# A change to a kernel

A Trainium2 kernel in raw Bass. Each change is traced through the code before it is run; then its result is given, and at the end why.

## The inputs

From the reference program:

~~~python
D_MODEL = 1024
BATCH = 1
SEQ = 512
DEPTH = 2
HEAD_DIM = 64
EPS = 1e-6
N_BRANCH = 3
CONV_WIDTH = D_MODEL
CONV_KERNEL = 31
RET_HEADS = 4
RET_QK_DIM = D_MODEL // RET_HEADS
RET_V_DIM = 2 * RET_QK_DIM
RET_CHUNK = 128
RET_THETA = 10000.0
ATTN_HEADS = D_MODEL // HEAD_DIM
ATTN_KV_HEADS = 4
ATTN_WINDOW = 128
ATTN_BLOCK = 128
ROPE_THETA = 500000.0
ROPE_DIM = HEAD_DIM // 4
IN_SPLITS = (
    2 * CONV_WIDTH,
    CONV_WIDTH,
    RET_HEADS * RET_QK_DIM,
    RET_HEADS * RET_QK_DIM,
    RET_HEADS * RET_V_DIM,
    RET_HEADS * RET_V_DIM,
    ATTN_HEADS * HEAD_DIM,
    ATTN_KV_HEADS * HEAD_DIM,
    ATTN_KV_HEADS * HEAD_DIM,
    ATTN_HEADS * HEAD_DIM,
    N_BRANCH * D_MODEL,
)
IN_WIDTH = sum(IN_SPLITS)
DEPTH_2 = 1
CHUNK = 64
GM_BLOCK = 128
GM_GROUP_DIM = 128
GM_WIDTH = D_MODEL
GM_GROUPS = GM_WIDTH // GM_GROUP_DIM
HG_DK = 128
HG_DV = 128
HG_HEADS = D_MODEL // 128
HG_KWIDTH = HG_HEADS * HG_DK
HG_WIDTH = HG_HEADS * HG_DV
HG_CHUNK = 16
def setup_inputs(seed=0):
    out = dict(first_inputs(seed))
    for name, value in second_inputs(seed + 1).items():
        if name != "x":
            out[name + "_2"] = value
    return out
def setup_inputs(seed=0):
    import zlib
    import numpy as np
    out = dict(_drawn_inputs(seed))
    spreads = {}
    factors = {'conv_b': 3.066,
     'conv_ln_g': 5.144,
     'conv_ln_b': 5.909,
     'q_norm_g': 8.0,
     'k_norm_g': 8.0,
     'attn_sink': 8.0}
    for name, (base, spread) in spreads.items():
        noise = np.random.default_rng([zlib.crc32(name.encode()), seed]).standard_normal(out[name].shape)
        drawn = base * np.exp(spread * noise) if base else spread * noise
        out[name] = __import__('jax').numpy.asarray(drawn.astype(out[name].dtype))
    for name, factor in factors.items():
        out[name] = (out[name] * factor).astype(out[name].dtype)
    return out
~~~

## The kernel

This version passes the check below. Parts that the changes do not touch are left out, as marked.

~~~python
import concourse.bass as bass
from concourse import mybir
from contextlib import ExitStack
P = 128
T = 512
PRIMED = 1
D = 1024
NT = D // P
DEPTH = 2
TAPS = 31
PAD = TAPS // 2
PARTNER = [r + 8 if r < 8 else r - 8 if r < 16 else r for r in range(32)]
# ... lines 13 to 28 left out
LAYER_GROUPS = 39
# ... lines 30 to 32 left out
BLOCK_G = DEPTH * LAYER_GROUPS
BLOCK_U = DEPTH * LAYER_USES
HG, GM_V, HG_OUT, GM_U, GM_OUT, MIX_OUT, PLE = (0, 8, 10, 14, 16, 20, 22)
# ... lines 36 to 44 left out
B_LN0, B_IN, B_GM, B_LB, B_OG, B_LN1, B_LN2, B_PLE = 0, 16, 80, 96, 112, 120, 136, 152
# ... lines 46 to 48 left out
def build(nc, ins, out, xsave):
    f32, f32r, i16, i32 = mybir.dt.float32, mybir.dt.float32r, mybir.dt.int16, mybir.dt.int32
    A = mybir.ActivationFunctionType
# ... lines 52 to 54 left out
    with ctx:
# ... lines 56 to 82 left out
        gem = ctx.enter_context(nc.psum_tensor("gem", [P, 4, T], f32))
# ... lines 84 to 95 left out
        QK, OT, ST, SG, TT, VF = (tiles(U_A, 4), tiles(U_B, 4), tiles(U_C, 4), tiles(U_SG, 4),
# ... lines 97 to 109 left out
        PB = [[U[:, U_T:U_T + T], U[:, U_T + T:U_T + 2 * T]],
              [U[:, U_T + 8 * P:U_T + 11 * P], U[:, U_T + 11 * P:U_T + 14 * P]],
              [U[:, U_T + 14 * P:U_T + 17 * P], U[:, U_T + 17 * P:U_T + 20 * P]]]
        PT = [[U[:, U_C + 2 * T:U_C + 3 * T], U[:, U_C + 3 * T:U_C + 4 * T]],
              [U[:, U_VT + 3 * T:U_VT + 3 * T + 3 * P], U[:, U_VF + T:U_VF + T + 3 * P]],
              [U[:, U_DT:U_DT + 3 * P], U[:, U_DT + 3 * P:U_DT + 6 * P]]]
        TH = U[:, U_VT + 2 * T:U_VT + 3 * T]
        ZT = part[:, :]
        MG, XN = tiles(U_A, 8), tiles(U_C, 8)
        DS = U[:, U_T:U_T + T]
        DSQ, VAR = U[:, U_VF:U_VF + T], U[:, U_VF + T:U_VF + 2 * T]
        F1, F2, BC, EB, ENB, E3, QS, KD = (U[:, n * T:(n + 1) * T] for n in range(8))
        KE, QD, VFH, SMK = (U[:, n * T:(n + 1) * T] for n in (8, 9, 10, 13))
        KT, VTK = tiles(11 * T, 4, P), tiles(12 * T, 4, P)
        KES, QDS = (dict(zip(SEGMENTS, [first] + [U[:, n * T:(n + 1) * T] for n in rest]))
                    for first, rest in ((KE, (14, 16, 18)), (QD, (15, 17, 19))))
        SS = tiles(20 * T, 3, P)
        at, DEC, KF, QF = 21 * T, {}, {}, {}
        for w in SEGMENTS:
            DEC[w], KF[w], QF[w] = (U[:, a:a + T // w] for a in range(at, at + 3 * T // w, T // w))
            at += 3 * T // w
        OH, OSQ, HT = (U[:, n * T:(n + 1) * T] for n in (22, 23, 24))
        VG = XC = tiles(0, 8)
        MG2 = PL = tiles(U_C, 8)
        SGB = tiles(U_SG, 4)
        GW = U[:, U_SG + 1024:U_SG + 2048].rearrange("p (a b) -> p a b", a=NT)
        GB = U[:, U_T + 1024:U_T + 2048].rearrange("p (a b) -> p a b", a=NT)
        VNT = tiles(U_VF, 2)
        GW2 = tiles(U_SG + 1024, 2)
        NEGLG, NSK, DW = sm[:, 0:8], sm[:, 8:24], sm[:, 24:56]
        EPS, EPS5, ONE = sm[:, 56:57], sm[:, 57:58], sm[:, 58:59]
        MX, DEN = sm[:, 59:63], sm[:, 63:67]
        NM, RSUM, ES = ([sm[:, c:c + 4], sm[:, c + 4:c + 8]] for c in (67, 83, 91))
        REC = [sm[:, c:c + 4] for c in (99, 103, 107)]
        VS, VM = sm[:, 67:71], sm[:, 71:75]
        EPS64 = rsq[:, 64:65]
        LB, OML, NBF, LBT = lbs[:, 0:8], lbs[:, 8:16], lbs[:, 16:24], lbs[:, 24:40]
        def key_parts(L, pr):
            return tuple(t[:, 6 + pr, :] for t in Z[L])
        def query_parts(L, p):
            return tuple(t[:, (p + 4) % 6, :] for t in Z[L])
        def mean_parts(n):
            if n == 1:
                return SUMS
            return tuple(t[:, 7, :] for t in (H if n == 0 else Z)[DEPTH])
        def sem(name):
            return ctx.enter_context(nc.semaphore(name))
        raw_in = [sem(f"raw_in{i}") for i in range(2)]
        hi_done, lo_done, slab_done = sem("hi_done"), sem("lo_done"), sem("slab_done")
        evac = [sem(f"evac{b}") for b in range(4)]
        const_in, x_in, x_out, tab_in, vec_in = (sem(n) for n in ("const_in", "x_in", "x_out", "tab_in", "vec_in"))
        x_first = [sem(f"x_first{i}") for i in range(4)]
        gm_in, gb_in, p_in, out_done = (sem(n) for n in ("gm_in", "gb_in", "p_in", "out_done"))
        consts, passed = sem("consts"), sem("passed")
        sq_ready, sq_added, sq_sum, ssq, rstd = (sem(n) for n in ("sq_ready", "sq_added", "sq_sum", "ssq", "rstd"))
        ln_part, ln_mean, ln_cent, ln_rest, ln_off, ln_dsq, ln_var, ln_mul, ln_hi, ln_out = (sem(n) for n in (
            "ln_part", "ln_mean", "ln_cent", "ln_rest", "ln_off", "ln_dsq", "ln_var", "ln_mul", "ln_hi", "ln_out"))
        ds_ready, far_ready = sem("ds_ready"), sem("far_ready")
# ... lines 168 to 174 stand in the diff
        qk_high, qk_ready, v_mean, v_high, st_mul, st_high = (sem(n) for n in (
            "qk_high", "qk_ready", "v_mean", "v_high", "st_mul", "st_high"))
        vt_done, vt_ready = sem("vt_done"), sem("vt_ready")
        pv_done, o_ready, conv_done = sem("pv_done"), sem("o_ready"), sem("conv_done")
        osq, ossq, ovar, orstd = (sem(n) for n in ("osq", "ossq", "ovar", "orstd"))
        k_high, k_ready, x_high, x_ready = sem("k_high"), sem("k_ready"), sem("x_high"), sem("x_ready")
        a_sq, a_low, a_ssq, a_rs, a_kn, a_rope = (sem(n) for n in (
            "a_sq", "a_low", "a_ssq", "a_rs", "a_kn", "a_rope"))
        s_done, m_ready, p_exp, r_ready, p_ready0, p_ready1 = (sem(n) for n in (
            "s_done", "m_ready", "p_exp", "r_ready", "p_ready0", "p_ready1"))
        t_done, t_ready, ao_done, ao_read, th_ready = (sem(n) for n in (
            "t_done", "t_ready", "ao_done", "ao_read", "th_ready"))
        csum, cmean, cssq, cvar, crstd, cn, cs = (sem(n) for n in (
            "csum", "cmean", "cssq", "cvar", "crstd", "cn", "cs"))
        lb_arg, lb_exp, lb_ready = (sem(n) for n in ("lb_arg", "lb_exp", "lb_ready"))
        f_ready, lf_ready, scan_done, gap_ready, eb_ready, gap_exp, ke_ready, qd_ready = (sem(n) for n in (
            "f_ready", "lf_ready", "scan_done", "gap_ready", "eb_ready", "gap_exp", "ke_ready", "qd_ready"))
        klev_ready, lev_ready = sem("klev_ready"), sem("lev_ready")
        hg_t, hg_tr, hg_sc, hg_sel, hg_p, hg_up, hg_inter = (sem(n) for n in (
            "hg_t", "hg_tr", "hg_sc", "hg_sel", "hg_p", "hg_up", "hg_inter"))
        hg_osq, hg_var, hg_rstd = sem("hg_osq"), sem("hg_var"), sem("hg_rstd")
        ones_ready = sem("ones_ready")
        merged_in, merged_hi = sem("merged_in"), sem("merged_hi")
        vn_ready, vn_t, vnt_ready, gm_done, gm_read = (sem(n) for n in (
            "vn_ready", "vn_t", "vnt_ready", "gm_done", "gm_read"))
        sg_used = sem("sg_used")
        block = ctx.enter_context(nc.Block())
        def apart(eng):
            eng.sem_inc(passed, 1)
        @block.sync
        def _(sp):
            W = ins["slabs"]
            sp.dma_start(raw[:, 0, :], W[0]).then_inc(raw_in[0], 16)
            for i in range(4):
                sp.dma_start(XN[:, 2 * i:2 * i + 2, :], ins["x"][:, 2 * i:2 * i + 2, :]).then_inc(x_first[i], 16)
            sp.dma_start(raw[:, 1, :], W[1]).then_inc(raw_in[1], 16)
            with sp.Fori(1, N_SLABS // 2) as g:
                for s in range(2):
                    sp.wait_ge(lo_done, g * 2 + (s - 1))
                    sp.dma_start(raw[:, s, :], W[g * 2 + s]).then_inc(raw_in[s], 16)
            for n, i in enumerate(LAST_ORDER):
                sp.wait_ge(out_ready, n + 1)
                sp.dma_start(out[i], yr[:, i, :]).then_inc(out_done, 16)
            sp.wait_ge(out_done, 16 * NT)
            sp.wait_ge(x_out, 16 * (DEPTH - 1))
        @block.gpsimd
        def _(pool):
            pool.memset(ones[:, :], 1.0).then_inc(consts, 1)
            pool.memset(EPS, RMS_EPS).then_inc(consts, 1)
            pool.memset(EPS5, LN_EPS).then_inc(consts, 1)
            pool.memset(ONE, 1.0).then_inc(consts, 1)
            pool.memset(EPS64, 64 * RMS_EPS).then_inc(consts, 1)
            pool.memset(cv[:, :, 0:PAD], 0.0).then_inc(consts, 1)
            pool.memset(cv[:, :, PAD + T:VW], 0.0).then_inc(consts, 1)
            def low(G, k):
                pool.wait_ge(hi_done, G * 4 + (k + 1))
                for h in range(2):
                    c = slice(h * NT * P // 2, (h + 1) * NT * P // 2)
# ... lines 233 to 240 left out
                last.then_inc(p_ready1, 1)
            def lows(a, b):
                while a % 4 and a < b:
                    low(a // 4, a % 4)
                    a += 1
                if a // 4 < b // 4:
                    with pool.Fori(a // 4, b // 4) as G:
                        for k in range(4):
                            low(G, k)
                for n in range(max(a, b // 4 * 4), b):
                    low(n // 4, n % 4)
            at = 0
            for L in range(DEPTH):
                first = (L * LAYER_GROUPS + ATT[0]) * 4 + 7
                clear = (L * LAYER_GROUPS + GLU[0]) * 4 + 8
                lows(at, clear)
                if L:
                    pool.wait_ge(z_ready, L * 40 + PRIMED)
                for h in range(2):
                    pool.memset(yr[:, 4 * h:4 * h + 4, :], 0.0).then_inc(yr_clear, 1)
                    low((clear + h) // 4, (clear + h) % 4)
                lows(clear + 2, first)
                for p in range(9):
                    if p:
                        probabilities(L, 3 * p - 1)
                    if p < 8:
                        low((first + p) // 4, (first + p) % 4)
                        probabilities(L, 3 * p + 1)
                at = first + 8
            lows(at, N_SLABS)
            pool.wait_ge(ds_ready, 1)
            for i in LAST_ORDER[3:]:
                pool.tensor_tensor(cv[:, i, 0:T], cv[:, i, 0:T], DS, O.add).then_inc(far_ready, 1)
        @block.tensor
        def _(pe):
            pe.sem_inc(slab_done, 1)
            pe.wait_ge(consts, 1)
            pe.wait_ge(ones_ready, 1)
            (hhi, hlo), (zhi, zlo) = H[DEPTH], Z[DEPTH]
            def gemm(G, k, outs, first=None):
                pe.wait_ge(lo_done, G * 4 + (k + 1))
                for bank, uses, terms in outs:
                    pe.wait_ge(evac[bank], uses + PRIMED)
                    for n, (r, hi, lo) in enumerate(terms):
                        if first is not None:
                            pe.wait_ge(first[0], first[1] + (n + 1))
                        wh = whi[:, k % 4, r * P:(r + 1) * P]
                        wl = wlo[:, k % 4, r * P:(r + 1) * P]
                        o = gem[:, bank, :]
                        pe.matmul(o, wh, hi, start=(n == 0), stop=False)
                        pe.matmul(o, wh, lo, start=False, stop=False)
                        mm = pe.matmul(o, wl, hi, start=False, stop=(n == len(terms) - 1))
                mm.then_inc(slab_done, 1)
            def forms(n):
                (hhi, hlo), (zhi, zlo) = H[n], Z[n]
                def full(G, k, uses, hi, lo, n=NT, first=None, k0=0):
                    gemm(G, k, [(k % 4, uses + (k - k0) // 4, [(r, hi[:, r, :], lo[:, r, :]) for r in range(n)])], first)
                def hslab(G, k, uses, first=None, k0=0):
# ... lines 299 to 308 stand in the diff
                            wh, wl = (w[:, k % 4, r * P:(r + 1) * P] for w in (whi, wlo))
                            o = gem[:, k % 4, :]
                            pe.matmul(o, wh, hhi[:, r, :], start=(r == 0), stop=False)
                            pe.matmul(o, wh, hlo[:, r, :], start=False, stop=False)
                            mm = pe.matmul(o, wl, hhi[:, r, :], start=False, stop=(r == NT - 1))
                            if r == NT - 1:
                                mm.then_inc(slab_done, 1)
                def half(G, k, uses, first=None):
                    gemm(G, k, [((2 * k + j) % 4, uses + (2 * k + j) // 4,
                                 [(4 * j + r, zhi[:, r, :], zlo[:, r, :]) for r in range(4)]) for j in range(2)], first)
                return hslab, zslab, abreast, half
            def square_sum(n, bank):
                pe.wait_ge(sq_sum, n + 1)
                pe.matmul(xp[:, bank, :], ones[:, :], TT[:, 2, :], start=True, stop=False)
                pe.wait_ge(sq_ready, 8 * n + 8)
                pe.matmul(xp[:, bank, :], ones[:, :], TT[:, 1, :], start=False, stop=True).then_inc(ssq, 1)
            def mean_sum(n):
                pe.wait_ge(ln_part, n + 1)
                hi, lo = mean_parts(n)
                pe.matmul(xp[:, 0, :], ones_r[:, :], hi, start=True, stop=False)
                pe.matmul(xp[:, 0, :], ones_r[:, :], lo, start=False, stop=True).then_inc(ln_mean, 1)
            def shifted_sums(n, last):
                pe.wait_ge(ln_rest, (0, None, 1, 2)[n] + 1)
                pe.matmul(xp[:, 1, :], ones[:, :], TT[:, 3, :], start=True, stop=False)
                pe.wait_ge(ln_cent, 8 * n + 8)
                pe.matmul(xp[:, 1, :], ones[:, :], last, start=False, stop=True).then_inc(ln_off, 1)
                pe.wait_ge(sq_sum, DEPTH + n + 1)
                pe.matmul(xp[:, 2, :], ones[:, :], TT[:, 2, :], start=True, stop=False)
                pe.wait_ge(sq_ready, 8 * (DEPTH + n) + 8)
                pe.matmul(xp[:, 2, :], ones[:, :], TT[:, 1, :], start=False, stop=True).then_inc(ssq, 1)
            def layer(L):
                g0, u0 = L * LAYER_GROUPS, L * LAYER_USES
                (hhi, hlo), (zhi, zlo) = H[L], Z[L]
                hslab, zslab, abreast, half = forms(L)
                def plain_rows(i, a, b, arriving=False):
                    k = i % 4
                    for r in range(a, b):
                        if arriving:
                            pe.wait_ge(h_ready, L * 16 + (r + 1))
                        if r == 0:
                            pe.wait_ge(lo_done, (g0 + GLU[0]) * 4 + (i + 1))
                            pe.wait_ge(evac[k], u0 + GLU[1] + i // 4 + PRIMED)
                        wh, wl = (w[:, k, r * P:(r + 1) * P] for w in (whi, wlo))
                        pe.matmul(gem[:, k, :], wh, zhi[:, r, :], start=(r == 0), stop=False)
                        pe.matmul(gem[:, k, :], wh, zlo[:, r, :], start=False, stop=False)
                        mm = pe.matmul(gem[:, k, :], wl, zhi[:, r, :], start=False, stop=(r == NT - 1))
                        if r == NT - 1:
                            mm.then_inc(slab_done, 1)
                if L:
                    for r in range(NT):
                        for i in range(3):
                            plain_rows(i, r, r + 1, arriving=(i == 0))
                        if r == 1:
                            square_sum(L, 0)
                else:
                    plain_rows(0, 0, 5, arriving=True)
                    plain_rows(1, 0, 5)
                    square_sum(L, 0)
# ... lines 367 to 378 left out
                def values(G, u):
                    for s in range(4):
# ... lines 381 to 393 left out
                        mm.then_inc(slab_done, 1)
# ... lines 395 to 486 left out
                def rows(k, a, b):
                    bank, use = (k, u) if k < 4 else (3, u + (k - 3))
                    for r in range(a, b):
# ... lines 490 to 497 left out
                        if r == NT - 1:
                            mm.then_inc(slab_done, 1)
                def qk(t):
# ... lines 501 to 513 left out
                    for n, cols in spans(c):
                        lo, hi = max(n - 1, 0), min(n + 2, 4)
                        for q, key, first, last in ((qh, kh, True, False), (ql, kh, False, False), (qh, kl, False, True)):
                            for hf in range(2):
                                d = slice(hf * 64, hf * 64 + 64)
                                mm = pe.matmul(scores_of(t, hf)[:, cols], q[d, n * P:(n + 1) * P],
                                               key[d, lo * P:hi * P], start=first, stop=last)
# ... lines 521 to 577 left out
                def gate_rows(k, a, b):
                    for r in range(a, b):
# ... lines 580 to 586 left out
                        if r == NT - 1:
                            mm.then_inc(slab_done, 1)
# ... lines 589 to 607 left out
                def branch_out(G, u, first=None):
                    hslab(G, 0, u)
                    zslab(G, 1, u, first)
# ... lines 611 to 631 left out
            hslab, zslab, abreast, half = forms(DEPTH)
            G, u = BLOCK_G + HG, BLOCK_U + HG
            abreast(G, range(3), u, 16 * DEPTH)
            hslab(G, 3, u)
            def head_products(p, G, u, cuts):
                def rows(a, b):
                    for n in range(a, b):
# ... lines 639 to 646 left out
                        if r == NT - 1:
                            mm.then_inc(slab_done, 1)
# ... lines 649 to 691 left out
                pe.matmul(xp[:, 2, :], ones[:, :], OSQ, start=True, stop=True).then_inc(hg_var, 1)
                rows(cuts[4], 32)
            head_products(0, BLOCK_G + 1, BLOCK_U + 1, (14, 16, 18, 23, 27))
            head_products(1, BLOCK_G + 2, BLOCK_U + 2, (0, 11, 15, 19, 24))
            head_products(2, BLOCK_G + 3, BLOCK_U + 3, (0, 9, 13, 17, 22))
            with pe.Fori(3, 7) as p:
                head_products(p, BLOCK_G + 1 + p, BLOCK_U + 1 + p, (0, 6, 11, 15, 20))
            Gv, uv = BLOCK_G + GM_V, BLOCK_U + GM_V
            head_products(7, Gv, uv, (0, 6, 11, 15, 23))
            for k in range(4, 8):
                hslab(Gv, k, uv)
            Go, uo = BLOCK_G + HG_OUT, BLOCK_U + HG_OUT
            def branch_out(G, u, first=None):
                hslab(G, 0, u)
                zslab(G, 1, u, first)
                hslab(G, 2, u)
                zslab(G, 3, u)
            Z0 = DEPTH * 40
            branch_out(Go, uo, (z_ready, Z0 + PRIMED))
            mean_sum(1)
            branch_out(Go + 1, uo + 1)
            branch_out(Go + 2, uo + 2)
            square_sum(DEPTH + 1, 2)
            branch_out(Go + 3, uo + 3)
            def spatial(i):
                pe.wait_ge(vnt_ready, i + 1)
                if i >= 2:
                    pe.wait_ge(gm_read, i - 1)
                for tb in range(4):
                    mm = pe.matmul(xp[:, 2 + i % 2, tb * P:(tb + 1) * P], VNT[:, i % 2, tb * P:(tb + 1) * P],
                                   GW[:, i, :], start=True, stop=True)
                mm.then_inc(gm_done, 1)
            for i in range(NT):
                hslab(BLOCK_G + GM_U, i, BLOCK_U + GM_U)
                pe.wait_ge(vn_ready, i + 1)
                for tb in range(4):
                    mm = pe.transpose(xp[:, i % 2, tb * P:(tb + 1) * P], VG[:, i, tb * P:(tb + 1) * P], ident[:, :])
                mm.then_inc(vn_t, 1)
                if i:
                    spatial(i - 1)
            spatial(7)
            with pe.Fori(0, 4) as it:
                branch_out(BLOCK_G + (it + GM_OUT), BLOCK_U + (it + GM_OUT), (z_ready, Z0 + 8 + PRIMED))
            merged = [(r, hhi[:, r, :], hlo[:, r, :]) for r in range(NT)]
            for i in range(NT):
                gemm(BLOCK_G + MIX_OUT + i // 4, i % 4, [(i % 4, BLOCK_U + MIX_OUT + i // 4, merged)],
                     (z_ready, Z0 + 16 + PRIMED) if i == 0 else None)
                if i == 2:
                    mean_sum(2)
            Gp, up = BLOCK_G + PLE, BLOCK_U + PLE
            for k in range(2):
                pe.wait_ge(lo_done, Gp * 4 + (k + 1))
                pe.wait_ge(h_ready, 16 * DEPTH + 10)
                for j in range(4):
                    pe.wait_ge(evac[j], up + k + PRIMED)
                    for r in range(2):
                        wh, wl = (w[:, k, (2 * j + r) * P:(2 * j + r + 1) * P] for w in (whi, wlo))
                        o = gem[:, j, :]
# ... lines 750 to 760 stand in the diff
            for n in FF_GROUPS:
                with pe.Fori(0, n // 2) as it:
                    for k in range(2, 6):
                        hslab(Gp + (it + (2 + m0 // 4)), k, up + (it + (4 + m0 // 4)), k0=2)
                m0 += 2 * n
                for i in range(NT):
                    zslab(Gp + (2 + m0 // 4) + i // 4, 2 + i % 4, up + (4 + m0 // 4) + i // 4,
                          (z_ready, z0 + PRIMED) if i == 0 else None, n, k0=2)
                    if z0 + n == Z0 + 24 + sum(FF_GROUPS) and i == 2:
                        mean_sum(3)
                m0, z0 = m0 + 8, z0 + n
            shifted_sums(3, cv[:, 7, 0:T])
        @block.scalar
        def _(act):
            for b in range(4):
                act.sem_inc(evac[b], 1)
            act.sem_inc(hg_rstd, 1)
            act.dma_start(vec[:, :], ins["vecs"][0]).then_inc(vec_in, 16)
            for n, (dst, name) in enumerate(((ident, "ident"), (blk64, "blk64"), (amask, "amask"),
                                             (dist, "dist"), (vec2, "vec2"))):
                act.dma_start(dst[:, :], ins[name]).then_inc(const_in, 16)
            act.dma_start(tab[:, :, :], ins["tab_ret"]).then_inc(tab_in, 16)
            def high(G, k, free=True):
                act.wait_ge(raw_in[k % 2], G * 32 + 16 * (k // 2 + 1))
                if free:
                    act.wait_ge(slab_done, G * 4 + (k - 3) + PRIMED)
                act.activation(whi[:, k % 4, :], raw[:, k % 2, :], A.Copy).then_inc(hi_done, 1)
            def tick(G, k):
                high(G, k + 3)
                act.wait_ge(slab_done, G * 4 + (k + 1) + PRIMED)
            def read(k, dst, func, bias=0.0, scale=1.0, bank=None):
                b = k % 4 if bank is None else bank
                act.activation(dst, gem[:, b, :], func, bias=bias, scale=scale).then_inc(evac[b], 1)
            def log_exp():
                act.preload_act_table_set("natural_log_exp_and_others")
            def inv_sqrt(dst, src, n, eps, count):
                act.activation(dst, src, A.Ln, bias=eps, scale=1.0 / n)
                act.drain()
                act.activation(dst, dst, A.Exp, scale=-0.5).then_inc(count, 1)
            def square(n, i, src):
                if i >= 3:
                    act.wait_ge(sq_added, 5 * n + (i - 2))
                act.activation(TT[:, i % 2 if i else 2, :], src, A.Square).then_inc(sq_ready, 1)
            def norm_root(n, eps):
                act.wait_ge(ssq, n + 1)
                inv_sqrt(RS, xp[:, 0 if n < DEPTH else 2, :], D, eps, rstd)
            def shifted_root(n):
                act.wait_ge(ln_off, (0, None, 1, 2)[n] + 1)
                act.activation(DSQ, xp[:, 1, :], A.Square, scale=1.0 / D).then_inc(ln_dsq, 1)
                if n == 3:
                    act.activation(DS, xp[:, 1, :], A.Copy, scale=-1.0 / D).then_inc(ds_ready, 1)
                act.wait_ge(ln_var, (0, None, 1, 2)[n] + 1)
                act.activation(RS, VAR, A.Ln, bias=EPS5)
                act.drain()
                act.activation(ROOT, RS, A.Exp, scale=-0.5).then_inc(rstd, 1)
            def centered(n, i, src):
                act.wait_ge(ln_cent, 8 * n + i + 1)
                square(DEPTH + n, i, src)
            def ln_high(n, i, src, gcol):
                act.wait_ge(ln_mul, (0, None, 8)[n] + i + 1)
                act.activation(H[DEPTH][0][:, i, :], src, A.Identity, bias=vec2[:, gcol + NT + i:gcol + NT + i + 1])\
                    .then_inc(ln_hi, 1)
# ... lines 823 to 825 left out
            def plain_high(L, i):
                act.activation(Z[L][0][:, i, :], XN[:, i, :], A.Copy, scale=vec[:, C_NORM + i:C_NORM + i + 1])\
# ... lines 828 to 830 left out
            act.activation(ones_r[:, :], ones[:, :], A.Copy).then_inc(ones_ready, 1)
# ... lines 832 to 842 left out
            def layer(L):
# ... lines 844 to 853 left out
                def normed_high(tiles):
                    for i in tiles:
                        act.wait_ge(n_made, L * 8 + i + 1)
                        act.activation(H[L][0][:, i, :], xp[:, 1 + i % 2, :], A.Copy).then_inc(n_hi, 1)
                def scaled_gate(k):
                    act.wait_ge(evac[k + 1], u0 + GLU[1] + PRIMED)
                    act.wait_ge(scaled, L * PLAIN + k + 1)
                    read(k, SG[:, k // 2, :], A.Sigmoid)
# ... lines 862 to 873 left out
                act.wait_ge(slab_done, G * 4 + 4 + PRIMED)
                with act.Fori(PLAIN // 4, 4) as it:
                    for k in range(4):
                        tick(g0 + (it + GLU[0]), k)
                        if k % 2 == 0:
                            act.wait_ge(evac[k + 1], u0 + (it + GLU[1]) + PRIMED)
                            read(k, SG[:, k // 2, :], A.Sigmoid)
# ... lines 881 to 885 left out
                def qk_highs(hd, r):
                    act.wait_ge(roped, L * 8 + hd * 2 + (r + 1))
                    act.activation(zhi[:, 4 + 2 * r:6 + 2 * r, :], xp[:, 2:4, :], A.Copy).then_inc(qk_high, 1)
                def values(G, hd):
# ... lines 890 to 893 left out
                    for tb in range(4):
                        if tb < 3:
                            act.wait_ge(v_done, L * 12 + hd * 3 + (tb + 1))
                        else:
                            act.wait_ge(slab_done, G * 4 + 8 + PRIMED)
                        act.activation(VT[:, tb, :], gem[:, tb, :], A.Copy, accum_out=VS[:, tb:tb + 1])\
# ... lines 900 to 905 left out
                def o_read(hd, v):
                    act.wait_ge(pv_done, L * 16 + hd * 4 + (v + 1))
                    act.activation(OT[:, v, :], xp[:, v % 2, :], A.Copy).then_inc(o_ready, 1)
                def gates(G, hd):
# ... lines 910 to 912 left out
                    for k in range(4):
# ... lines 914 to 918 left out
                        read(k, SG[:, k, :], A.Silu)
                        if k < 2:
                            act.wait_ge(st_mul, L * 8 + hd * 2 + (k + 1))
                            act.activation(zhi[:, 2 * k:2 * k + 2, :], xp[:, 2:4, :], A.Copy).then_inc(st_high, 1)
# ... lines 923 to 957 left out
                read(0, KA[:, 0, :], A.Copy)
                tick(G + 1, 1)
                read(1, KA[:, 1, :], A.Copy)
                tick(G + 1, 2)
                read(2, VF[:, 0, :], A.Copy)
# ... lines 963 to 965 left out
                read(3, VF[:, 1, :], A.Copy)
# ... lines 967 to 980 left out
                read(0, QR[0], A.Copy)
                if L == 0:
                    act.activation(blk64_r[:, :], blk64[:, :], A.Copy)
                a_square(0)
                for v in range(2):
                    act.wait_ge(vt_done, L * 2 + v + 1)
                    act.activation(VTA[:, :, v * P:(v + 1) * P],
                                   xp[:, 2 + v, :].rearrange("p (a b) -> p a b", a=4), A.Copy)\
                        .then_inc(vt_ready, 1)
                for k in range(1, 4):
                    tick(G + 2, k)
                    read(k, QR[k], A.Copy)
# ... lines 993 to 996 left out
                def keys_high(pr):
                    act.wait_ge(a_rope, L * 10 + pr + 1)
                    act.activation(key_parts(L, pr)[0], KA[:, pr, :], A.Copy).then_inc(k_high, 1)
                def queries_high(p):
                    act.wait_ge(a_rope, L * 10 + 3 + p)
                    act.activation(query_parts(L, p)[0], QR[p], A.Copy).then_inc(x_high, 1)
# ... lines 1003 to 1015 left out
                read(0, QR[4], A.Copy)
# ... lines 1017 to 1020 left out
                def turned_p(t):
# ... lines 1022 to 1024 left out
                    for hf in range(2):
                        act.wait_ge(t_done, L * 48 + t * 2 + hf + 1)
                        act.activation(PT[t % 3][hf][:, 0:w], xp[:, hf, 0:w], A.Copy).then_inc(t_ready, 1)
# ... lines 1028 to 1041 left out
                for k in range(1, 4):
# ... lines 1043 to 1046 left out
                    act.wait_ge(slab_done, G * 4 + (k + 1) + PRIMED)
                    read(k, QR[4 + k], A.Copy)
                    act.drain()
                    a_square(k + 6)
                for t in range(1, 27):
# ... lines 1052 to 1057 left out
                    if t % 3 == 2 and t < 24:
                        act.wait_ge(slab_done, G * 4 + (4 + p + 1) + PRIMED)
# ... lines 1060 to 1074 left out
                def att_gates(it, done=0):
                    for k in range(4):
                        if k >= done:
                            high(Ga + it, k + 3)
                        act.wait_ge(slab_done, (Ga + it) * 4 + (k + 1) + PRIMED)
                        if k < 2:
                            act.wait_ge(evac[k + 2], ua + it + PRIMED)
                            read(k, SG[:, k, :], A.Sigmoid, bias=vec[:, bass.ds(it * 2 + (C_BG + 16 + k), 1)])
                def gate_ticks(ph, base):
                    with act.Fori(0, 4) as it:
                        G, u = g0 + (it + ph[0]), u0 + (it + ph[1])
                        for k in range(4):
                            tick(G, k)
                            if k % 2 == 0:
                                act.wait_ge(evac[k + 1], u + PRIMED)
                                read(k, SG[:, k // 2, :], A.Sigmoid, bias=vec[:, bass.ds(it * 2 + (base + k // 2), 1)])
# ... lines 1091 to 1102 left out
                with act.Fori(0, 2) as it:
                    for k in range(4):
# ... lines 1105 to 1107 left out
                        read(k, SG[:, k, :], A.Silu)
# ... lines 1109 to 1116 left out
                with act.Fori(0, 2) as it:
                    for k in range(4):
                        tick(g0 + (it + RET_GATE[0]), k)
                        act.wait_ge(z_ready, L * 40 + 32 + it * 4 + PRIMED)
                        read(k, SG[:, k, :], A.Sigmoid, bias=vec[:, bass.ds(it * 4 + (C_BG + 8 + k), 1)])
# ... lines 1122 to 1140 left out
                if L < DEPTH - 1:
                    act.wait_ge(layer_done, L + 1 + PRIMED)
# ... lines 1143 to 1148 left out
            for i in range(NT):
                ln_high(0, i, XN[:, i, :], B_LN0)
# ... lines 1151 to 1156 left out
            def el_f(G, hd, first=False):
                act.preload_act_table(A.Sigmoid)
                if first:
                    act.wait_ge(slab_done, G * 4 + 1 + PRIMED)
# ... lines 1161 to 1165 left out
                read(0, F2, A.Sigmoid, bias=nbf, scale=-1.0)
# ... lines 1167 to 1169 left out
            def el_i(G, hd):
                tick(G, 1)
                read(1, VFH, A.Identity, bias=col(B_IN + 32, hd))
# ... lines 1173 to 1178 left out
            def el_q(G, hd):
# ... lines 1180 to 1182 left out
                read(2, QS, A.Silu, bias=col(B_IN + 16, hd))
            def el_g(G, hd):
                tick(G, 3)
                dst = cv[:, hd, 0:T]
                read(3, dst, A.Silu, bias=col(B_IN + 40, hd))
# ... lines 1188 to 1192 left out
            act.wait_ge(slab_done, G * 4 + 2 + PRIMED)
            read(1, VFH, A.Identity, bias=col(B_IN + 32, 0))
            el_q(G, 0)
            el_g(G, 0)
            def head_turned(p):
                for n, dst in enumerate((KT, VTK)):
                    act.wait_ge(hg_t, p * 2 + (n + 1))
                    act.activation(dst, xp[:, n, :].rearrange("p (a b) -> p a b", a=4), A.Copy)\
                        .then_inc(hg_tr, 1)
            def head_norm(p):
                act.wait_ge(hg_inter, p + 1)
                act.wait_ge(z_ready, DEPTH * 40 + p + PRIMED)
                act.activation(OH, xp[:, 3, :], A.Copy)
# ... lines 1206 to 1221 left out
            for k in range(8):
                tick(G, k)
                if k == 0:
                    act.wait_ge(hg_sc, 16)
                    act.wait_ge(lev_ready, 8)
                read(k, VG[:, k, :], A.Gelu_apprx_tanh, bias=col(B_IN + 8, k))
                if k == 1:
                    log_exp()
                    head_norm(7)
                    act.preload_act_table(A.Gelu_apprx_tanh)
            act.preload_act_table(A.Sigmoid)
            act.wait_ge(z_ready, DEPTH * 40 + 8 + PRIMED)
            def gates2(G, u, base, ks=range(4)):
                for k in ks:
                    tick(G, k)
                    if k % 2 == 0:
                        act.wait_ge(evac[k + 1], u + PRIMED)
                        read(k, SGB[:, k // 2, :], A.Sigmoid, bias=base(k // 2))
            G, u = BLOCK_G + HG_OUT, BLOCK_U + HG_OUT
            hb = B_IN + 56
            gates2(G, u, lambda r: col(hb, r))
            act.dma_start(GW, ins["gm_w"]).then_inc(gm_in, 16)
            for i in range(NT):
                centered(1, i, VG[:, i, :])
            gates2(G + 1, u + 1, lambda r: col(hb, 2 + r))
            gates2(G + 2, u + 2, lambda r: col(hb, 4 + r))
            log_exp()
            norm_root(DEPTH + 1, EPS5)
            act.dma_start(GB, ins["gm_b"]).then_inc(gb_in, 16)
            act.preload_act_table(A.Sigmoid)
            gates2(G + 3, u + 3, lambda r: col(hb, 6 + r))
            act.preload_act_table(A.Gelu_apprx_tanh)
            for i in range(NT):
                tick(BLOCK_G + GM_U, i)
                read(i, cv[:, i, 0:T], A.Gelu_apprx_tanh, bias=col(B_IN, i))
                act.wait_ge(vn_t, i + 1)
                act.activation(VNT[:, i % 2, :], xp[:, i % 2, :], A.Copy).then_inc(vnt_ready, 1)
            u = BLOCK_U + GM_OUT
            act.preload_act_table(A.Sigmoid)
            act.wait_ge(evac[1], u + PRIMED)
            act.wait_ge(evac[3], u + PRIMED)
            with act.Fori(0, 3) as it:
                gates2(BLOCK_G + (it + GM_OUT), BLOCK_U + (it + GM_OUT), lambda r: col(B_IN + 48, it * 2 + r))
            G, u = BLOCK_G + GM_OUT + 3, BLOCK_U + GM_OUT + 3
            gates2(G, u, lambda r: col(B_IN + 48, 6 + r), range(3))
            act.wait_ge(merged_in, 1)
            for i in range(7):
                act.activation(H[DEPTH][0][:, i, :], MG2[:, i, :], A.Copy).then_inc(merged_hi, 1)
            tick(G, 3)
            act.wait_ge(z_ready, DEPTH * 40 + 16 + PRIMED)
            act.dma_start(GW2, ins["p"]).then_inc(p_in, 16)
            log_exp()
            for i in range(NT):
                high(BLOCK_G + MIX_OUT + i // 4, i % 4 + 3)
                for j in LN_TURNS[i]:
                    centered(2, j, XC[:, j, :])
            Gp, up = BLOCK_G + PLE, BLOCK_U + PLE
# ... lines 1279 to 1296 stand in the diff
            for i in range(5, NT):
                ln_whole(i, XC[:, i, :], B_LN1, ln_out)
            act.preload_act_table(A.Sigmoid)
            for k in range(2, 10):
                tick(Gp, k)
                act.wait_ge(sg_used, max(k - 2 - 3, 0) + PRIMED)
                read(k, SGB[:, k % 4, :], A.Sigmoid, bias=col(B_PLE, k - 2))
            m0 = 0
            act.preload_act_table(A.Silu)
            for g, n in enumerate(FF_GROUPS):
                with act.Fori(0, n // 2) as it:
                    for k in range(2, 6):
                        Gf = Gp + (it + (2 + m0 // 4))
                        tick(Gf, k)
                        if k % 2 == 0:
                            act.wait_ge(z_ready, it * 2 + (DEPTH * 40 + 24 + sum(FF_GROUPS[:g])) + PRIMED)
                            act.wait_ge(sg_used, 8 + PRIMED)
                            read(k, SGB[:, (k - 2) // 2, :], A.Silu)
                m0 += 2 * n
                if g < 2:
                    with act.Fori(0, 2) as it:
                        for k in range(2, 6):
                            high(Gp + (it + (2 + m0 // 4)), k + 3)
                else:
                    log_exp()
                    for i in range(NT):
                        if i < 5:
                            high(Gp + (2 + m0 // 4), i + 5)
                        for j in LN_TURNS[i]:
                            centered(3, j, cv[:, j, 0:T])
                m0 += 8
            shifted_root(3)
            for n, i in enumerate(LAST_ORDER):
                act.wait_ge(ln_mul, 16 + n + 1)
                ln_whole(i, cv[:, i, 0:T], B_LN2, out_ready)
        @block.vector
        def _(dve):
            tt, ts, stt = dve.tensor_tensor, dve.tensor_scalar, dve.scalar_tensor_tensor
            dve.sem_inc(z_ready, 1)
            dve.sem_inc(ke_ready, 1)
            dve.sem_inc(qd_ready, 1)
            dve.sem_inc(sg_used, 1)
            dve.sem_inc(layer_done, 1)
            dve.wait_ge(consts, 7)
            (hhi, hlo), (zhi, zlo) = H[DEPTH], Z[DEPTH]
            def split(hi, lo, src, count):
                dve.tensor_copy(hi, src)
                dve.drain()
                tt(lo, src, hi.bitcast(f32), O.subtract).then_inc(count, 1)
            def ln_bank(n, i):
                return (2 + i if n == 3 else i) % 4
            def add_square(n, i):
                dve.drain()
                dve.wait_ge(sq_ready, 8 * n + i + 1)
                tt(TT[:, 2, :], TT[:, 2, :], TT[:, i % 2, :], O.add).then_inc(sq_added if i < 6 else sq_sum, 1)
            def ln_tiles(n, src, make, off):
                def lessened(x, by):
                    return stt(x, xp[:, 0, :], -4.0 / (D * by), x, O.mult, O.add)
# ... lines 1355 to 1369 left out
                for i in range(3, 7):
                    made(i)
                    first = src(2) if i == 3 else TT[:, 3, :]
                    rest = tt(TT[:, 3, :], first, src(i), O.add)
# ... lines 1374 to 1428 left out
            def layer(L):
                g0, u0 = L * LAYER_GROUPS, L * LAYER_USES
                (hhi, hlo), (zhi, zlo) = H[L], Z[L]
                def product(G, k):
                    dve.wait_ge(slab_done, G * 4 + (k + 1) + PRIMED)
# ... lines 1434 to 1449 left out
                def early_conv(first, end):
                    for i in range(first // TAPS, -(-end // TAPS)):
                        a, b = max(first - i * TAPS, 0), min(end - i * TAPS, TAPS)
# ... lines 1453 to 1501 left out
                def conv(i, first, end):
                    dve.drain()
                    if first == 0:
# ... lines 1505 to 1507 left out
                    for n in range(first, end):
# ... lines 1509 to 1592 left out
                def add_out(G, u, ks=range(4)):
                    for k in ks:
# ... lines 1595 to 1844 left out
                if L < DEPTH - 1:
# ... lines 1846 to 1852 left out
                    dve.drain().then_inc(layer_done, 1)
# ... lines 1854 to 1859 left out
            def product(G, k):
                dve.wait_ge(slab_done, G * 4 + (k + 1) + PRIMED)
# ... lines 1862 to 1972 left out
            def merge(G, u, tile, first, ks=(1, 3)):
                for k in ks:
# ... lines 1975 to 1977 left out
                    if first:
# ... lines 1979 to 2035 left out
            def mixed(i):
                product(BLOCK_G + MIX_OUT + i // 4, i % 4)
                return stt(XC[:, i, :], yr[:, i, :], ALPHA, gem[:, i % 4, :], O.mult, O.add)
            ln_tiles(2, lambda i: XC[:, i, :], mixed, lambda i: (yr[:, i, :], ALPHA))
            Gp, up = BLOCK_G + PLE, BLOCK_U + PLE
            ln_root(2, lambda i: XC[:, i, :])
            ln_halves(2, lambda i: XC[:, i, :], B_LN1)
            for k in range(2, 10):
                i = k - 2
                dve.wait_ge(evac[k % 4], up + 3 + (k - 2) // 4 + PRIMED)
                tt(TT[:, k % 2, :], SGB[:, k % 4, :], PL[:, i, :], O.mult).then_inc(sg_used, 1)
# ... lines 2047 to 2050 left out
            for n in FF_GROUPS:
                with dve.Fori(0, n // 2) as it:
                    G, u = Gp + (it + (2 + m0 // 4)), up + (it + (4 + m0 // 4))
# ... lines 2054 to 2062 left out
                def added(i):
                    k = 2 + i % 4
                    product(Gp + (2 + m0 // 4) + i // 4, k)
# ... lines 2066 to 2218 left out
~~~

## The check

Each version is built for the chip and then run in the instruction-level simulator with its race detector on. The run must end, and the outputs must be finite and agree with the reference within bounds. A version can fail by a data race, a semaphore race, a deadlock, NaN or inf, wrong values, a read of memory that it has not written, or a refusal by the build. The simulator fills memory that was never written with NaN and refuses most reads of bytes that still belong to an earlier tile.

## Change 1, to the kernel above

~~~diff
--- before.py
+++ after.py
@@ -168,7 +168,7 @@
         h_ready, z_ready = sem("h_ready"), sem("z_ready")
         rs_ready, scaled, yr_clear = sem("rs_ready"), sem("scaled"), sem("yr_clear")
         p_hi, n_made, n_hi = sem("p_hi"), sem("n_made"), sem("n_hi")
-        layer_done, out_ready = sem("layer_done"), sem("out_ready")
+        layer_done, out_ready, p_done = sem("layer_done"), sem("out_ready"), sem("p_done")
         lg_ready, dt_arg, dt_ready, roped = sem("lg_ready"), sem("dt_arg"), sem("dt_ready"), sem("roped")
         v_done, v_sums, v_ready, score_done, st_ready = (sem(n) for n in (
             "v_done", "v_sums", "v_ready", "score_done", "st_ready"))
@@ -299,10 +299,10 @@
                     full(G, k, uses, hhi, hlo, first=first, k0=k0)
                 def zslab(G, k, uses, first=None, n=NT, k0=0):
                     full(G, k, uses, zhi, zlo, n, first, k0)
-                def abreast(G, ks, uses, first, k0=0):
+                def abreast(G, ks, uses, first, k0=0, opening=None):
                     for r in range(NT):
                         pe.wait_ge(h_ready, first + (r + 1))
-                        for k in ks:
+                        for k in opening if opening and r == 0 else ks:
                             if r == 0:
                                 pe.wait_ge(lo_done, G * 4 + (k + 1))
                                 pe.wait_ge(evac[k % 4], uses + (k - k0) // 4 + PRIMED)
@@ -750,11 +750,10 @@
                         pe.matmul(o, wh, zhi[:, r, :], start=(r == 0), stop=False)
                         pe.matmul(o, wh, zlo[:, r, :], start=False, stop=False)
                         mm = pe.matmul(o, wl, zhi[:, r, :], start=False, stop=(r == 1))
-                    if j == 3:
-                        mm.then_inc(slab_done, 1)
+                    mm.then_inc(slab_done if j == 3 else p_done, 1)
                     if k == 0 and j == 1:
                         shifted_sums(2, XC[:, 7, :])
-            abreast(Gp, range(2, 5), up + 2, 16 * DEPTH + 10, k0=2)
+            abreast(Gp, range(2, 5), up + 2, 16 * DEPTH + 10, k0=2, opening=(2, 4, 3))
             for k in range(5, 10):
                 hslab(Gp, k, up + 2, k0=2)
             m0, z0 = 0, Z0 + 24
@@ -1279,18 +1278,21 @@
             act.wait_ge(z_ready, DEPTH * 40 + 24 + PRIMED)
             high(Gp, 3)
             shifted_root(2)
-            act.wait_ge(slab_done, Gp * 4 + 1 + PRIMED)
-            read(0, PL[:, 0, :], A.Copy)
+            def projected(k, j):
+                if j == 3:
+                    act.wait_ge(slab_done, Gp * 4 + k + 1 + PRIMED)
+                else:
+                    act.wait_ge(p_done, k * 3 + j + 1)
+                read(j, PL[:, k * 4 + j, :], A.Copy)
+            projected(0, 0)
+            projected(0, 1)
+            projected(0, 2)
             high(Gp, 4)
-            read(1, PL[:, 1, :], A.Copy)
-            ln_high(2, 0, XC[:, 0, :], B_LN1)
-            read(2, PL[:, 2, :], A.Copy)
-            ln_high(2, 1, XC[:, 1, :], B_LN1)
-            read(3, PL[:, 3, :], A.Copy)
-            ln_high(2, 2, XC[:, 2, :], B_LN1)
-            act.wait_ge(slab_done, Gp * 4 + 2 + PRIMED)
-            for j in (2, 3, 0, 1):
-                read(j, PL[:, 4 + j, :], A.Copy)
+            projected(0, 3)
+            for i in range(3):
+                ln_high(2, i, XC[:, i, :], B_LN1)
+                projected(1, i)
+            projected(1, 3)
             for i in range(3, NT):
                 ln_high(2, i, XC[:, i, :], B_LN1)
                 ln_whole(i - 3, XC[:, i - 3, :], B_LN1, ln_out)
~~~

### Trace

1. The diff in order.
   - Hunk 1 adds the semaphore `p_done`.
   - Hunk 2 gives `abreast` an `opening` that replaces `ks` for row r = 0.
   - Hunk 3 makes each projection group (k = 0, 1; j = 0..3) increment `p_done` for j < 3 and `slab_done` for j = 3, and passes `opening=(2, 4, 3)`.
   - Hunk 4 replaces the ScalarE reads of `gem` banks 0..3 into `PL[0..7]`. Each now waits on its own bank's group, the order of the k = 1 reads is 0, 1, 2, 3, and three `ln_high` calls lie between them.

2. Semaphore budget. Counting the printed declarations with `raw_in` as 2, `evac` as 4 and `x_first` as 4 gives 135 before the change and 136 after. The Trainium skill's overview gives 256 per NeuronCore, of which some are reserved. `p_done` is entered in the same context and starts at zero; no priming increment exists and its waits carry no `PRIMED`.

3. `p_done` counts. TensorE increments for (0,0), (0,1), (0,2), (1,0), (1,1), (1,2), giving 1..6. The wait is `k * 3 + j + 1`: 1, 2, 3 for k = 0 and 4, 5, 6 for k = 1. They match. One engine increments, and the skill's TensorE page states that MATMULs start and complete in program order, so value 4 can mean only group (1,0). No other increment can meet the wait.

4. Which matmul carries the increment? `mm` at that line is the last `wl` product at r = 1 with `stop=(r == 1)`, so the bank's group is complete. `shifted_sums(2, ...)` is called after the increment and has no `mm` of its own. For j = 3 the wait is `Gp * 4 + k + 1 + PRIMED`: Gp*4+2 for k = 0 and Gp*4+3 for k = 1, the same values as the removed waits. `slab_done` still rises once per slab.

5. Bank reuse. For k = 0, TensorE waits `evac[j] >= up + 1`; for k = 1, `up + 2`; in `abreast`, with k0 = 2, k = 2, 3, 4 all give `(k - 2) // 4 = 0`, so `up + 3` on banks 2, 3, 0. ScalarE's `read(j, ...)` increments `evac[j]` once in `projected(0, j)` and once in `projected(1, j)`. So (1,0) overwrites bank 0 only after `projected(0, 0)` has read it, and k = 4 opens bank 0 only after `projected(1, 0)`.

6. Could early reads collide in PSUM? While ScalarE reads bank 0, after `p_done` 1 and `shifted_root(2)`, TensorE can be writing `gem` banks 2 and 3. `gem` is [128, 4, 512] fp32, one 2 KiB bank per index. The bank being read is not written until its `evac` count allows. No pair shares a bank.

7. Does the earlier write to `PL` overrun a reader? `PL` and `MG2` are the same bytes. `MG2` was read for `merged_hi` and for the merge, before the MIX_OUT products; ScalarE has passed `high(Gp, 3)`, which waits `slab_done >= Gp*4 + 1`, all earlier slabs. The only work formerly covered by the removed slab wait is the rest of k = 0 and `shifted_sums(2)`. That reads `ones`, `TT[:, 1..3]`, `XC[:, 7, :]`, weights and Z. `XC` is live beside `PL` later, when `ln_high(2, 3..7)` reads it. `TT` is live beside `XN`, at the same `U_C`, during layer 0's squares. These uses require disjoint storage, although the offsets are in lines left out. `shifted_root(2)` also waits `ln_off`, past the `XC[:, 7]` product. The suspicion closes.

8. Readers of `PL`. VectorE's first reader waits `evac[2] >= up + 4` at k = 2. Bank 2 has `projected(0, 2)`, `projected(1, 2)` and the SGB read as its increments up + 2, up + 3, up + 4, and ScalarE is strict FIFO. At k = 2 it needs `PL[0]`, at k = 9 `PL[7]`; all eight reads precede the SGB loop on ScalarE.

9. Opening order. At r = 0 the order is 2, 4, 3; each sets `start=True` on banks 2, 0, 3. Rows 1..7 use `ks` = 2, 3, 4, and the increments at r = 7 come in slab order 2, 3, 4. The conditional in the `for` header parses as a choice of iterable. The first block call passes no `opening` and keeps `ks`.

10. Can k = 4 before k = 3 hang? k = 4 needs `lo_done >= Gp*4 + 5`. GpSimd's `low` needs `hi_done`, from `high(Gp, 4)`, which waits `slab_done >= Gp*4 + 2`: slab k = 0 complete. That needs `evac` up + 1 on all banks, given by the MIX_OUT evacuations, and `shifted_sums(2)`, whose inputs `centered(2, ...)` and VectorE's `ln_tiles(2, ...)` supplied earlier. `high(Gp, 4)` precedes every k = 1 read on ScalarE. Its slot `whi[:, 0]` is free when slab k = 0 is done. Slabs up to k = 2 were lifted in the MIX_OUT loop (i = 7 gives slab Gp*4 + 2), k = 3 by `high(Gp, 3)`.

11. Run the new ScalarE chain. `projected(0, 0..2)` need groups (0, 0..2), and (0, 2) follows `shifted_sums`, already fed. `projected(0, 3)` needs slab k = 0. `ln_high(2, 0)` needs `ln_mul` 9 from VectorE, which follows `shifted_root(2)`'s root. `projected(1, 0)` needs `p_done` 4: slab 1 lifted, `evac[0]` up + 2. `ln_high(2, 1)` and `projected(1, 1)` are alike; `projected(1, 3)` needs slab k = 1, whose bank 3 was freed by `projected(0, 3)`. None of these TensorE groups waits on `h_ready` beyond 16*DEPTH + 10, needed already for k = 0.

12. VectorE side. Its halves wait for `ln_hi`, and ScalarE's next `ln_high` waits on `ln_mul` and, before it, on TensorE's k = 1 groups between. `abreast` at r = 0 waits `h_ready` + 1, then `evac[2]`, which follows `ln_high(2, 2)`; ScalarE needs nothing from `abreast` until `tick(Gp, 2)`. The body of `ln_halves` is left out; the order of `ln_high` 0..7 and `ln_whole` that it meets is unchanged. No cycle shows.

13. H overwrite by `ln_high(2, 0)`: it still follows `slab_done` of slab k = 0, through `projected(0, 3)`, so the merged products that read H are complete.

14. Weighing. Counts, banks and ordering all close. The riskiest new access is ScalarE's read of bank 0 while TensorE is still inside slab k = 0; `act.wait_ge(p_done, k * 3 + j + 1)` together with the `evac[j]` wait closes it. The arithmetic is unchanged, since only the order of independent groups moves. The forecast is a pass.

Verdict before the run: it passes the check (chance of passing: 93 in 100).

### Result

The version passed the check. It also gave the right result on a Trainium2 chip.

## Why change 1 passed

A near version failed with a data race:

~~~text
PsumBankConflict: PSUM bank conflict (core 0): Activation READ(gem) and the earlier PE WRITE(gem) both use PSUM bank 2, partitions 0-31, and nothing orders them: the earlier instruction is PE instruction #11825 and engine Activation is only synchronized with PE instructions through #11822.
Prior Instruction I-10009 :  PE Matmult out=[dt.float32@gem_set+1024:[[2048, 128], [1, 512]]] in=[dt.float32r@zhi_set+3584:[[4096, 128], [1, 512]], dt.float32r@wlo_set+2944:[[4096, 128], [1, 128]]] start_tensor_calc=False stop_tensor_calc=True tile_size=(128, 128) tile_position=(0, 0)  update:S[slab_done]++1
[cut]
~~~

From that version to this one:

~~~diff
--- before.py
+++ after.py
@@ -300,8 +300,8 @@
                 def zslab(G, k, uses, first=None, n=NT, k0=0):
                     full(G, k, uses, zhi, zlo, n, first, k0)
-                def abreast(G, ks, uses, first, k0=0):
+                def abreast(G, ks, uses, first, k0=0, opening=None):
                     for r in range(NT):
                         pe.wait_ge(h_ready, first + (r + 1))
-                        for k in ks:
+                        for k in opening if opening and r == 0 else ks:
                             if r == 0:
                                 pe.wait_ge(lo_done, G * 4 + (k + 1))
@@ -754,5 +754,5 @@
                     if k == 0 and j == 1:
                         shifted_sums(2, XC[:, 7, :])
-            abreast(Gp, (4, 2, 3), up + 2, 16 * DEPTH + 10, k0=2)
+            abreast(Gp, range(2, 5), up + 2, 16 * DEPTH + 10, k0=2, opening=(2, 4, 3))
             for k in range(5, 10):
                 hslab(Gp, k, up + 2, k0=2)
~~~

The easiest place to break is the count on `slab_done`, which names no slab. After slabs 0 and 1 it stands at Gp*4+3. `tick(Gp, 2)` waits for `G * 4 + (k + 1) + PRIMED`, Gp*4+4, so it is satisfied by whichever slab of `abreast` finishes first; ScalarE then reads `gem` bank 2.

In this version `opening=(2, 4, 3)` applies only through `opening if opening and r == 0 else ks`. At r = 7, where `mm.then_inc(slab_done, 1)` stands, the order is `range(2, 5)`, so the first increment belongs to k = 2.

The near version used `(4, 2, 3)` in every row. Slab 4 incremented first and released the read of bank 2 early. The message fits exactly: ScalarE is synchronized through #11822, and the conflicting write #11825 is three matmuls later, the length of one row of k = 2. Its operands are `gem_set+1024` (bank 2), `zhi_set+3584` (r = 7) and `wlo_set+2944` (2*1024 + 7*128).

The counting rule comes from the code; the conflict from the message, with the PSUM skill page agreeing that a TensorE write and a ScalarE read must not meet in one bank and quadrant.

The trace in hindsight. Step 9 holds the deciding fact, "the increments at r = 7 come in slab order 2, 3, 4", but stops there: it never ties that order to `tick(Gp, 2)` and the bank 2 read, and step 14 names the bank 0 read as riskiest instead. Recounted and right: 135 semaphores before the change, `p_done` 1 to 6, `evac` up + 3 for k = 2, 3, 4, and Gp*4 + 2 as the last slab lifted at i = 7.

Step 7 rests partly on left-out tile offsets and merge lines, inferred from other uses; step 12 on the unseen body of `ln_halves`. The pass settles both doubts for the simulator, and the right chip result agrees.

To carry over. When matmul groups that share one counting semaphore are reordered, check the order of their final, incrementing matmuls against the slab each counted wait assumes; reordering only their opening row leaves that order alone.
